# A change to a kernel

A Trainium2 kernel in raw Bass. Each change is traced through the code before it is run; then its result is given, and at the end why.

## The inputs

From the reference program:

~~~python
D_MODEL = 2048
BATCH = 1
SEQ = 256
DEPTH = 1
CTX_LEN = 256
GRID_W = 64
ATTN_HEADS = 8
ATTN_HEAD_DIM = 64
ATTN_VALUE_DIM = 2 * ATTN_HEAD_DIM
ATTN_WIDTH = ATTN_HEADS * ATTN_VALUE_DIM
QK_WIDTH = 2 * ATTN_HEADS * ATTN_HEAD_DIM
ROPE_THETA = 10000.0
Q_BLOCK = 128
POOL_WINDOWS = (2, 4, 8, 16)
POOL_GROUPS = len(POOL_WINDOWS)
POOL_WIDTH = D_MODEL // 2
POOL_GROUP_DIM = POOL_WIDTH // POOL_GROUPS
N_BRANCHES = 2
D_FF = 4 * D_MODEL
EPS = 1e-6
Q_OFF = 0
K_OFF = Q_OFF + QK_WIDTH
V_OFF = K_OFF + QK_WIDTH
P_OFF = V_OFF + ATTN_WIDTH
G_OFF = P_OFF + POOL_WIDTH
IN_WIDTH = G_OFF + N_BRANCHES * D_MODEL
DEPTH_2 = 2
N_MIXERS = 3
HEAD_DIM = 64
ROPE_DIM = HEAD_DIM // 4
ROPE_THETA_2 = 500000.0
NORM_EPS = 1e-5
A_HEADS = D_MODEL // HEAD_DIM
A_KV_HEADS = A_HEADS // 8
A_GROUP = A_HEADS // A_KV_HEADS
A_WIDTH = A_HEADS * HEAD_DIM
A_KV_WIDTH = A_KV_HEADS * HEAD_DIM
A_IN = 2 * A_WIDTH + 2 * A_KV_WIDTH
A_WINDOW = 128
A_QBLOCK = 128
B_HEADS = D_MODEL // HEAD_DIM
def setup_inputs(seed=0):
    out = dict(first_inputs(seed))
    for name, value in second_inputs(seed + 1).items():
        if name != "x":
            out[name + "_2"] = value
    return out
def setup_inputs(seed=0):
    import zlib
    import numpy as np
    out = dict(_drawn_inputs(seed))
    spreads = {}
    factors = {'q_norm_w': 4.414,
     'k_norm_w': 3.638,
     'lambda_q1': 8.0,
     'lambda_q2': 3.935,
     'norm_w_2': 8.0,
     'final_norm_w_2': 2.784,
     'a_sinks_2': 8.0,
     'b_cmp_k_pos_2': 8.0,
     'b_cmp_k_w1_2': 3.632,
     'b_cmp_k_w2_2': 3.637,
     'b_cmp_v_pos_2': 6.603}
    for name, (base, spread) in spreads.items():
        noise = np.random.default_rng([zlib.crc32(name.encode()), seed]).standard_normal(out[name].shape)
        drawn = base * np.exp(spread * noise) if base else spread * noise
        out[name] = __import__('jax').numpy.asarray(drawn.astype(out[name].dtype))
    for name, factor in factors.items():
        out[name] = (out[name] * factor).astype(out[name].dtype)
    return out
~~~

## The kernel

This version passes the check below. Parts that the changes do not touch are left out, as marked.

~~~python
from contextlib import ExitStack
import concourse.bass as bass
import concourse.mybir as mybir
import numpy as np
F32, F32R, I32 = mybir.dt.float32, mybir.dt.float32r, mybir.dt.int32
ACT = mybir.ActivationFunctionType
ALU = mybir.AluOpType
AX = mybir.AxisListType
P = 128
D = 2048
KT = D // P
NW = 512
UK = 4
L = 256
T = L // P
HEADS1, VD = 8, 128
W1 = 1024
EPS1, EPS2 = 1e-6, 1e-5
LAM_INIT = 0.8 - 0.6
HD = 64
KVG = 4
# ... lines 22 to 29 left out
UNIT, GROUP = {}, {}
UNITS = _g = 0
for _name, _nu, _ng in PHASES:
    UNIT[_name], GROUP[_name] = UNITS, _g
# ... lines 34 to 41 left out
RMS = {"rows": 0, "att1": 4, "mlp": 28, "a": 29, "b": 30, "final": 31}
# ... lines 43 to 54 left out
    before = sum(tiles[:n]) // 2
# ... lines 56 to 58 left out
def dit_kernel(nc, a, out):
    ctx = ExitStack()
    sb = lambda n, s, d=F32: ctx.enter_context(nc.sbuf_tensor(n, s, d))
    sem = lambda n: ctx.enter_context(nc.semaphore(n))
# ... lines 63 to 76 left out
    res3, rows3 = v3(res, D), v3(rows, D)
# ... lines 78 to 85 left out
    silu_c = sb("silu_c", [P, 2, KT])
    mean, rstd, neghalf = sb("mean", [P, 12]), sb("rstd", [P, 12]), sb("neghalf", [P, 12])
# ... lines 88 to 102 left out
    junk = big[:, 4096:6144]
# ... lines 104 to 126 left out
    hid = v3(rows[:, 0:2048], W1)
    q2, z2 = v3(big[:, 0:4096], D), v3(big[:, 4096:8192], D)
# ... lines 129 to 135 left out
    kTw = z2[0:HD, 0, 0:1024]
    kdup = z2[:, 0, 1024:2048].rearrange("p (t g n) -> p t g n", t=T, g=KVG)
    kcT = z2[:, 1, 0:1024]
    cmpv = z2[0:NC, 1, 0:256]
    cmpk_g, cmpv_g = cols1[0:HD, 0:NC], modcol[0:NC, :]
    v_g = z2[:, 1, 256:512].rearrange("p (w t n) -> p w t n", w=2, t=T)
    blkT = z2[:, 1, 1024:1984].rearrange("p (l g c) -> p l g c", l=16, g=KVG)
    w1c = v3(rows, 256)
    w2c = qkv[:, 8192:8448].rearrange("p (w k n) -> p w k n", w=2, k=2)
    hx, hy, hz = sm[0:60, 0, :], sm[0:60, 1, :], sm[0:60, 2, :]
    hT = v3(qkv[:, 6144 + 768:6144 + 888], 60)
    rope_t = [qkv[:, 8448 + 128 * n:8448 + 128 * (n + 1)] for n in range(4)]
    causal, windowed = tab[:, 0:384], tab[:, 384:640]
# ... lines 149 to 154 stand in the diff
    sm_b = [sm_a[0], [sm3[h // 4][:, h % 4, :] for h in range(HG)]]
    otmp = z2[:, 1, 512:1024]
    fin_w = big[:, 0:2048]
    acc = ctx.enter_context(nc.psum_tensor("acc", [P, 4, NW], F32))
    turn = ctx.enter_context(nc.psum_tensor("turn", [P, 2, NW], F32))
# ... lines 160 to 162 left out
    raw_in = [sem(f"raw_in{i}") for i in range(4)]
    hi_ready, lo_ready = sem("hi_ready"), sem("lo_ready")
    units_used = sem("units_used")
    acc_freed = sem("acc_freed")
    turned = sem("turned")
    hi_rounded, xt_ready = sem("hi_rounded"), sem("xt_ready")
    act_chain, dve_chain = sem("act_chain"), sem("dve_chain")
# ... lines 170 to 176 stand in the diff
    pe_passed, act_passed, dve_passed, pool_passed = (sem(n) for n in ("pe_passed", "act_passed", "dve_passed", "pool_passed"))
    lam_sum, half_set = sem("lam_sum"), sem("half_set")
    pool_in, pooled, pooled_copied = sem("pool_in"), sem("pooled"), sem("pooled_copied")
    slab_ready, slab_turned, slabT_ready = sem("slab_ready"), sem("slab_turned"), sem("slabT_ready")
# ... lines 181 to 187 stand in the diff
    probs_turned, out2, out2_taken = (sem(n) for n in ("probs_turned", "out2", "out2_taken"))
    probsT_ready = sem("probsT_act"), sem("probsT_dve")
    cmp_w_in, dup_ready, cmp_turned, cmp_copied, blk_ready, hid_ready = (sem(n) for n in (
        "cmp_w_in", "dup_ready", "cmp_turned", "cmp_copied", "blk_ready", "hid_ready"))
    gelu_x, gelu_arg, gelu_tanh, gelu_done, hT_turned, hT_ready, cmp_out, cmp_stored = (sem(n) for n in (
        "gelu_x", "gelu_arg", "gelu_tanh", "gelu_done", "hT_turned", "hT_ready", "cmp_out", "cmp_stored"))
    gate_ready, values_ready, gated, fin_in, out_sent = sem("gate_ready"), sem("values_ready"), sem("gated"), sem("fin_in"), sem("out_sent")
# ... lines 195 to 197 left out
    def chained(eng, signal):
        count = [0, 0]
        def link(ins, i=None):
            count[0] += 1
            ins.then_inc(signal, 1)
            eng.wait_ge(signal, plus(count[0], count[1], i))
        def looped(per, turns):
            count[1] = per
            start = count[0]
            def end():
                assert count[0] - start == per, (count[0] - start, per)
                count[0], count[1] = start + per * turns, 0
# ... lines 210 to 213 left out
    def _(sp):
        def load(u, src, i=None, per=0):
            if not (u < 4 and i is None):
                sp.wait_ge(lo_ready, plus(2 * (u - 3), 2 * per, i))
            sp.dma_start(raw[:, u % 4], src.rearrange("(k p) n -> p k n", p=P)).then_inc(raw_in[u % 4], 16)
# ... lines 219 to 224 left out
        with sp.Fori(1, 8) as j:
            for k in range(4):
                sp.wait_ge(lo_ready, 8 * j + 2 * (k - 3))
# ... lines 228 to 235 left out
        for half, c0 in ((0, 2 * D), (1, 5 * D)):
            with sp.Fori(0, 2) as j:
                for k in range(4):
                    up = (a["w_a_up"], a["w_b_up"])[k // 2]
                    u = UNIT["up"] + 24 * half + 3 * k
                    load(u, up[(k % 2) * 512:(k % 2 + 1) * 512, bass.ds(half * W1 + j * NW, NW)], j, 12)
                    for n in range(2):
                        m = 2 * k + n
                        load(u + 1 + n, a["w_mod"][(m % 4) * 512:(m % 4 + 1) * 512,
                                                   bass.ds(c0 + j * W1 + (m // 4) * NW, NW)], j, 12)
        column_blocks("wo", a["w_o"], 0, 4)
        with sp.Fori(0, 8) as e:
            for n in range(2):
                for k in range(4):
                    load(UNIT["mlp"] + 4 * n + k,
                         a["w_ff1"][k * 512:(k + 1) * 512, bass.ds(e * W1 + n * NW, NW)], e, 16)
            for n in range(4):
                for k in range(2):
                    load(UNIT["mlp"] + 8 + 2 * n + k,
                         a["w_ff2"][bass.ds(e * W1 + k * 512, 512), n * NW:(n + 1) * NW], e, 16)
        column_blocks("a_in", a["a_w_in"], 0, 5)
        column_blocks("a_z", a["a_w_in"], 0, 4, c0=D + 2 * KVG * HD)
        column_blocks("a_out", a["a_w_out"], 0, 4)
        column_blocks("b_att", a["b_w_in"], 0, 4, c0=D)
# ... lines 260 to 268 stand in the diff
        pool.dma_start(rows3, a["ctx"].rearrange("(t p) n -> p t n", p=P)).then_inc(rows_in, 16)
        pool.dma_start(res3, a["x"].rearrange("(t p) n -> p t n", p=P)).then_inc(rows_in, 16)
        small = [
            (sel[:, :], a["c_sel"]),
            (vec2[V_NORM1:V_NORM2, :], a["norm_attn_w"].rearrange("(r n) -> r n", n=P)),
# ... lines 274 to 285 left out
        for dst, src in small:
            slow = {"allow_slow_non_contiguous": True} if dst.dtype == I32 else {}
            pool.dma_start(dst, src, **slow).then_inc(params_in, 16)
        pool.wait_ge(half_set, 1)
        def root(n, width, i=None, per=0):
            pool.wait_ge(mean_ready, plus(n + 1, per, i))
            pool.tensor_tensor(rstd[:, 0:width], mean[:, 0:width], neghalf[:, 0:width], ALU.pow).then_inc(rstd_ready, 1)
# ... lines 293 to 305 left out
        pool.dma_start(ga_b, a["b_mod"][2 * D:3 * D].partition_broadcast(P)).then_inc(bias_in, 16)
        pool.dma_start(gm_b, a["b_mod"][5 * D:6 * D].partition_broadcast(P)).then_inc(bias_in, 16)
        pool.dma_start(tab[:, 0:672], a["c_masks"]).then_inc(masks_in, 16)
        pool.wait_ge(acc_freed, GROUP["wo"])
        pool.dma_start(res3, a["x"].rearrange("(t p) n -> p t n", p=P)).then_inc(x_in, 16)
        root(RMS["mlp"], 2)
        root(RMS["a"], 2)
        def queries(n, g):
            apart(pool, q_turned, 1 + plus(4 * n, 4, g), pool_passed)
            pool.tensor_copy(qs, q2[:, :, bass.ds(g * NW, NW)]).then_inc(qs_ready, 1)
        pool.wait_ge(roped, 1)
        with pool.Fori(0, KVG) as g:
            queries(0, g)
            apart(pool, out2, 2 + plus(4 * ROUND_A, 8, g), pool_passed)
            pool.tensor_copy(v_g[:, 0], kv_a[:, :, bass.ds(256 + g * HD, HD)]).then_inc(values_ready, 1)
# ... lines 321 to 340 left out
        pool.dma_start(fin_w, a["final_norm_w"].partition_broadcast(P)).then_inc(fin_in, 16)
        root(RMS["final"], 2)
    @block.scalar
    def _(act):
        for signal in (head_sq, exp1):
            act.sem_inc(signal, 1)
        link, looped = chained(act, act_chain)
        def split_halves(first, n, i=None, per=0):
            for k, half in ((h // 2, h % 2) for h in range(first, first + n)):
                if k < UNITS:
                    if half == 0:
                        act.wait_ge(raw_in[k % 4], plus(16 * (k // 4 + 1), 4 * per, i))
                    if k >= 2:
                        act.wait_ge(units_used, plus(2 * k - 3 + half, 2 * per, i))
                    on = slice(half * UK // 2, (half + 1) * UK // 2)
                    act.activation(whi[:, k % 2, on], raw[:, k % 4, on], ACT.Copy).then_inc(hi_ready, 1)
        def split(u, n, i=None, per=0):
            split_halves(2 * u, 2 * n, i, per)
# ... lines 359 to 361 left out
        def group_done(last, i=None, per=0):
            act.wait_ge(units_used, plus(2 * last + 2, 2 * per, i))
        def banks(g):
            return acc[:, 2 * (g % 2):2 * (g % 2) + 2, :]
        def build(g, k, dst, scale=None, shift=None, i=None, per=0):
# ... lines 367 to 369 left out
            if scale is None:
                act.activation(out2, bank, ACT.Copy).then_inc(hi_rounded, 1)
# ... lines 372 to 375 left out
            else:
# ... lines 377 to 382 left out
                act.activation(out2, mtmp[:, g % 2, :], ACT.Copy).then_inc(hi_rounded, 1)
# ... lines 384 to 388 left out
        act.activation(cols1[:, :], aux[:, 0, 0:P], ACT.Copy).then_inc(cols_ready, 1)
        act.wait_ge(cols_ready, 1)
        act.activation(silu_c[:, :, :].rearrange("p c k -> p (c k)"), cols1[:, 96:128], ACT.Silu).then_inc(silu_exp, 1)
        split(0, 2)
        u0 = UNIT["mod1"]
        act.wait_ge(rows_in, 32)
        with act.Fori(0, 4) as i:
            act.activation(junk, arena[:, bass.ds(i * D, D)], ACT.Square, accum_out=lam[:, 6:7]).then_inc(sumsq_ready, 1)
            for n in range(2):
# ... lines 398 to 401 left out
                act.activation(modrow1[0:4, n, :], acc[0:4, 2 * n, :], ACT.Copy).then_inc(acc_freed, 1)
        act.wait_ge(setup_turned, 2)
        act.activation(cols2[:, :], aux[:, 0, 0:V_END], ACT.Copy).then_inc(cols_ready, 1)
# ... lines 405 to 412 left out
        u0 = UNIT["ctx"]
        with act.Fori(0, 2) as i:
            for n in range(2):
                split(u0 + 4 * n + 2, 4, i, 8)
                group_done(u0 + 4 * n + 3, i, 8)
                act.activation(kv_out[:, i, 2:4, n * NW:(n + 1) * NW], banks(n), ACT.Copy).then_inc(acc_freed, 1)
        for g in range(8):
            build(BUILD["x"] + g, 2 * g, xhi, lambda k: scale_x[:, k:k + 1], lambda k: shift_x[:, k:k + 1])
        u0 = UNIT["in"]
        dst = [qk6[:, 0:2, :], qk6[:, 2:4, :], v1[:, 0:2, :], u_rows]
        for g in range(8):
# ... lines 424 to 427 left out
            act.activation(dst[g // 2][:, :, (g % 2) * NW:(g % 2 + 1) * NW], banks(g), ACT.Copy).then_inc(acc_freed, 1)
# ... lines 429 to 432 left out
        u0, g0 = UNIT["att"], GROUP["att"]
        with act.Fori(0, HEADS1) as h:
            act.wait_ge(slab_turned, 1 + (h + 1))
            act.activation(slabT, aux_flat[:, 0:768], ACT.Copy).then_inc(slabT_ready, 1)
# ... lines 437 to 442 left out
            def copy_probs(t):
                act.wait_ge(attn_turned, plus(t + 1, T, h))
                act.activation(probT, aux[:, 0, :], ACT.Copy).then_inc(attnT_ready, 1)
            def copy_output(t):
                act.wait_ge(head_out, plus(t + 1, T, h))
                act.activation(orow[:, t, :], aux[:, 1, 0:VD], ACT.Copy).then_inc(head_sq, 1)
# ... lines 449 to 457 left out
            group_done(u0 + 6, h, 8)
            act.activation(gates[:, :, bass.ds(h * NW, NW)], banks(0), ACT.Tanh, scale=0.5).then_inc(acc_freed, 1)
            act.wait_ge(modcol_ready, 1 + plus(4, 1, h))
            group_done(u0 + 7, h, 8)
            act.activation(modrow2[0:4, :], acc[0:4, 2, :], ACT.Copy).then_inc(modrow_ready, 1)
# ... lines 463 to 468 left out
        u0 = UNIT["up"]
        with act.Fori(0, 4) as i:
            split(u0 + 2, 6, i, 12)
            for n in range(2):
                if n == 0:
                    act.wait_ge(modcol_ready, 1 + plus(12, 1, i))
                group_done(u0 + 5 + 6 * n, i, 12)
                act.activation(modrow3[0:4, n, :], turn[0:4, n, :], ACT.Copy).then_inc(modrow_ready, 1)
# ... lines 477 to 484 stand in the diff
            def relu(n):
                group_done(u0 + 4 * n + 3, e, 16)
                act.activation(hid[:, :, n * NW:(n + 1) * NW], banks(n), ACT.Relu).then_inc(acc_freed, 1)
            def hidden(g):
                build(b0 + g, 2 * g, hhi, i=e, per=4)
# ... lines 490 to 505 left out
        def mean_squares():
            for t in range(T):
                act.activation(rows3[:, t], res3[:, t], ACT.Square, accum_out=lam[:, 6 + t:7 + t]).then_inc(sumsq_ready, 1)
# ... lines 509 to 517 left out
        u0 = UNIT["a_in"]
        for g in range(4):
# ... lines 520 to 528 left out
            if g == 0:
                act.wait_ge(norm_ready, 1)
            scaled(q2[:, :, g * NW:(g + 1) * NW], banks(g), ACT.Copy, norm_q).then_inc(acc_freed, 1)
        split_halves(2 * (u0 + 18), 8)
        group_done(u0 + 16 + 3)
        scaled(kv_a, banks(0), ACT.Copy, norm).then_inc(acc_freed, 1)
        def turn_keys(n, dst):
            act.wait_ge(kT_turned, n + 1)
            act.activation(dst, turn_flat[0:HD, :], ACT.Copy).then_inc(kT_ready, 1)
# ... lines 538 to 553 left out
        def copy_probs(r, g, per, p, keys):
# ... lines 555 to 557 left out
            act.activation(pT[0:n, p % 2, 0:w], turn[0:n, p % 2, 0:w], ACT.Copy).then_inc(probsT_ready[0], 1)
# ... lines 559 to 567 left out
        def gate(u0, g):
            apart(act, units_used, plus(2 * u0 + 8, 8, g), act_passed)
            scaled(q2[:, :, bass.ds(g * NW, NW)], banks(1), ACT.Tanh, norm_half).then_inc(gate_ready, 1)
# ... lines 571 to 582 left out
        u0, g0 = UNIT["b_att"], GROUP["b_att"]
        for n in range(4):
# ... lines 585 to 593 left out
            if n == 0:
                act.wait_ge(norm_ready, 2)
            if n < 3:
                scaled(kv6[:, :, n * NW:(n + 1) * NW], banks(g0 + n), ACT.Copy, norm).then_inc(acc_freed, 1)
            else:
                scaled(gate_b, banks(g0 + 3)[:, :, 0:B_GATES], ACT.Sigmoid, norm).then_inc(acc_freed, 1)
        def step(kind, n):
            if kind == "turn":
                act.wait_ge(cmp_turned, n + 1)
                act.activation(kcT, turn_flat, ACT.Copy).then_inc(cmp_copied, 1)
            elif kind == "hidden":
                act.wait_ge(hid_ready, n + 1)
                act.activation(hx, aux[0:60, 0, 0:256], ACT.Copy).then_inc(gelu_x, 1)
                act.wait_ge(gelu_arg, n + 1)
                act.activation(hy, hy, ACT.Tanh, scale=0.7978845608028654).then_inc(gelu_tanh, 1)
            elif kind == "turn_hidden":
                act.wait_ge(hT_turned, n + 1)
                act.activation(hT, v3(aux[:, 1, 0:120], 60), ACT.Copy).then_inc(hT_ready, 1)
            elif kind == "out":
                act.wait_ge(cmp_out, n + 1)
                if n == 0:
                    act.activation(cmpk[:, :], aux[0:HD, 0, 0:60], ACT.Copy).then_inc(cmp_stored, 1)
                else:
                    act.activation(cmpv, aux[0:NC, 0, 0:256], ACT.Copy).then_inc(cmp_stored, 1)
            else:
                turn_keys(n, (kTs, kTw)[n - 1])
        for u in range(16):
# ... lines 621 to 623 left out
            if u % 4 == 3:
                group_done(u0 + 16 + u)
                scaled(q2[:, :, u // 4 * NW:(u // 4 + 1) * NW], banks(g0 + u // 4), ACT.Copy, norm_q).then_inc(acc_freed, 1)
        with act.Fori(0, KVG) as g:
            queries(4, g, "b_z")
            rounds(ROUND_B, KEYS_B, g, sm_b, "b_z")
# ... lines 630 to 638 stand in the diff
            dve.sem_inc(signal, n)
        link, looped = chained(dve, dve_chain)
        bc = lambda ap, shape: ap.to_broadcast(shape)
        def split_halves(first, n, i=None, per=0):
            for k, half in ((h // 2, h % 2) for h in range(first, first + n)):
                if k < UNITS:
                    on = slice(half * UK // 2, (half + 1) * UK // 2)
                    dve.wait_ge(hi_ready, plus(2 * k + 1 + half, 2 * per, i))
                    dve.tensor_tensor(wlo[:, k % 2, on], raw[:, k % 4, on], whi[:, k % 2, on].bitcast(F32), ALU.subtract)\
                       .then_inc(lo_ready, 1)
        def split(u, n, i=None, per=0):
            split_halves(2 * u, 2 * n, i, per)
# ... lines 651 to 653 left out
        def group_done(last, i=None, per=0):
            dve.wait_ge(units_used, plus(2 * last + 2, 2 * per, i))
        def banks(g):
            return acc[:, 2 * (g % 2):2 * (g % 2) + 2, :]
        def build(g, k, hi, lo, scale=None, shift=False, i=None, per=0):
# ... lines 659 to 663 left out
            elif scale is None:
                dve.tensor_tensor(flat(lo), bank, flat(hi).bitcast(F32), ALU.subtract).then_inc(xt_ready, 1)
            else:
                for n in range(2):
                    ins = dve.scalar_tensor_tensor(lo[:, k + n, :], bank[:, n * L:(n + 1) * L], scale(k + n),
                                                   hi[:, k + n, :].bitcast(F32), ALU.mult, ALU.subtract)
                ins.then_inc(xt_ready, 1)
        def left_operand_of_conditions():
            sc = silu_c[:, :, :].rearrange("p c k -> p k c")
# ... lines 673 to 688 stand in the diff
        u0 = UNIT["mod1"]
        with dve.Fori(0, 4) as i:
            end = looped(0, 4)
            split(u0 + 2, 4, i, 8)
            dve.wait_ge(sumsq_ready, i + 1)
            dve.tensor_scalar(mean[:, 0:1], lam[:, 6:7], 1.0 / D, EPS1, ALU.mult, ALU.add).then_inc(mean_ready, 1)
            split(u0 + 6, 2, i, 8)
            dve.wait_ge(rstd_ready, i + 1)
            part = arena[:, bass.ds(i * D, D)]
            dve.tensor_scalar(part, part, rstd[:, 0:1], None, ALU.mult).then_inc(normed, 1)
            split(u0 + 8, 2, i, 8)
            dve.wait_ge(modcol_ready, 1 + (i + 1))
            dve.tensor_copy(modcol[:, bass.ds(i * 16, 16)], aux[:, 1, 0:16]).then_inc(modcol_taken, 1)
# ... lines 702 to 705 left out
        for c, (sc, sh) in enumerate(((scale_x, shift_x), (scale_ctx, shift_ctx))):
            link(dve.tensor_tensor(sc[:, :], mc[:, c, 16:32], cols1[:, 16:32], ALU.add))
            ins = dve.scalar_tensor_tensor(sc[:, :], sc[:, :], 1.0, cols2[:, V_NORM1:V_NORM1 + KT], ALU.add, ALU.mult)
            link(ins)
            ins = dve.tensor_tensor(sh[:, :], mc[:, c, 0:16], cols1[:, 0:16], ALU.add)
# ... lines 711 to 733 left out
        for part in (6.28125, 0.0019350051879882812, 3.0199159819567e-07):
# ... lines 735 to 738 left out
        dve.tensor_scalar(angk, angk, -1.0, float(np.float32(np.pi / 2)), ALU.mult, ALU.add).then_inc(sin_arg, 1)
# ... lines 740 to 750 left out
        def prepare(h, i, root):
            src = qk6[:, :, bass.ds(h * P, P)]
            link(dve.tensor_tensor(slab2, src, src, ALU.mult), i)
            link(dve.tensor_reduce(mean[:, 0:12], slab2.rearrange("p s (c d) -> p (s c) d", c=2), AX.X, ALU.add), i)
            dve.tensor_scalar(mean[:, 0:12], mean[:, 0:12], 1.0 / HD, EPS1, ALU.mult, ALU.add).then_inc(mean_ready, 1)
            dve.wait_ge(rstd_ready, root)
# ... lines 757 to 765 left out
            dve.tensor_tensor(slab, slab, slab2, ALU.add).then_inc(slab_ready, 1)
        prepare(0, None, RMS["att1"] + 1)
        u0 = UNIT["att"]
        def head(h, i, last=False):
# ... lines 770 to 778 left out
            def output(t):
# ... lines 780 to 783 left out
                dve.tensor_scalar(mean[:, 0:1], mean[:, 0:1], 1.0 / VD, EPS1, ALU.mult, ALU.add).then_inc(mean_ready, 1)
                dve.wait_ge(rstd_ready, plus(root, 3, h))
# ... lines 786 to 803 left out
            dve.tensor_copy(modcol[:, bass.ds(h * 8, 8)], acc[:, 3, 0:8]).then_inc(modcol_taken, 1)
# ... lines 805 to 816 left out
        dve.tensor_tensor(shift_x[:, :], mc[:, 0, 0:16], cols1[:, 48:64], ALU.add).then_inc(cond_ready, 1)
        dve.wait_ge(bias_in, 32)
        for half, gate in enumerate((ga_b, gm_b)):
            u0 = UNIT["up"] + 24 * half
            with dve.Fori(0, 2) as i:
                end = looped(1, 2)
                split(u0 + 2, 10, i, 12)
                group_done(u0 + 9, i, 12)
                cols = bass.ds(half * W1 + i * NW, NW)
                for n, (dst, g) in enumerate(((upa, cols), (upb, bass.ds(D + half * W1 + i * NW, NW)))):
                    for t in range(T):
                        ins = dve.scalar_tensor_tensor(dst[:, t, :], gates[:, t, g], 1.0, acc[:, 2 * n + t, :], ALU.add, ALU.mult)
                    ins.then_inc(acc_freed, 1) if n == 0 else link(ins, i)
                dve.tensor_tensor(rows3[:, :, cols], upa, upb, ALU.add).then_inc(acc_freed, 1)
                split(u0 + 12, 2, i, 12)
                dve.wait_ge(modcol_ready, 1 + plus(13 + 2 * half, 1, i))
                part = gate[:, bass.ds(i * W1, W1)]
                dve.tensor_tensor(part, aux_flat, part, ALU.add).then_inc(modcol_taken, 1)
# ... lines 835 to 837 left out
        dve.wait_ge(x_in, 16)
        u0, g0 = UNIT["wo"], GROUP["wo"]
        with dve.Fori(0, 2) as i:
            end = looped(2, 2)
            for n in range(2):
                split(u0 + 4 * n + 2, 4, i, 8)
                group_done(u0 + 4 * n + 3, i, 8)
                cols = bass.ds(i * W1 + n * NW, NW)
# ... lines 846 to 853 stand in the diff
        link(dve.memset(yacc, 0.0))
        norm_a = lambda k: cols2[:, V_NORM_A + k:V_NORM_A + k + 1]
        norm_b = lambda k: cols2[:, V_NORM_B + k:V_NORM_B + k + 1]
        def quarter(e, u0, g0, b0, s0, last=False):
            def square(n):
                dve.wait_ge(acc_freed, plus(g0 + n + 1, 6, e))
                part = hid[:, :, n * NW:(n + 1) * NW]
                dve.tensor_tensor(part, part, part, ALU.mult).then_inc(squared, 1)
# ... lines 862 to 873 left out
            for n in range(4):
# ... lines 875 to 879 left out
                group_done(u0 + 9 + 2 * n, e, 16)
                cols = slice(n * NW, (n + 1) * NW)
                part = yacc[:, :, cols]
                dve.tensor_tensor(part, banks(n), part, ALU.add).then_inc(acc_freed, 1)
                if last:
                    dve.wait_ge(acc_freed, g0 + 2 + n + 1)
# ... lines 886 to 892 stand in the diff
            dve.tensor_scalar(norm_q[:, :], rstd[:, 0:T], HD ** -0.5, None, ALU.mult)
            dve.tensor_scalar(norm_half[:, :], rstd[:, 0:T], 0.5, None, ALU.mult).then_inc(norm_ready, 1)
        with dve.Fori(0, 7) as e:
            quarter(e, UNIT["mlp"], GROUP["mlp"], BUILD["hidden"], 0)
        quarter(None, UNIT["mlp"] + 7 * 16, GROUP["mlp"] + 7 * 6, BUILD["hidden"] + 7 * 4, 14, last=True)
# ... lines 898 to 900 left out
        norms(1, RMS["a"])
        split(UNIT["a_in"] + 3, 3)
        def rotate(x, n_heads, i=None):
            x1, x2 = x[:, :, :, 0:ROT], x[:, :, :, ROT:2 * ROT]
            shape = [P, T, n_heads, ROT]
            cos, sin = (bc(w[:, :, :].unsqueeze(2), shape) for w in (ropc, rops))
            tmp = [r[:, 0:T * n_heads * ROT].rearrange("p (t h d) -> p t h d", t=T, d=ROT) for r in rope_t]
            for dst, src, w in ((tmp[0], x1, cos), (tmp[1], x2, sin), (tmp[2], x2, cos), (tmp[3], x1, sin)):
                ins = dve.tensor_tensor(dst, src, w, ALU.mult)
            link(ins, i)
            dve.tensor_tensor(x1, tmp[0], tmp[1], ALU.subtract)
            ins = dve.tensor_tensor(x2, tmp[2], tmp[3], ALU.add)
            return ins
        heads_of = lambda x, n: x.rearrange("p t (h d) -> p t h d", h=n)
        with dve.Fori(0, 4) as i:
            end = looped(2, 4)
            dve.wait_ge(acc_freed, GROUP["a_in"] + 1 + i)
# ... lines 918 to 920 left out
        dve.wait_ge(acc_freed, GROUP["a_z"])
        rotate(heads_of(kv_a[:, :, 0:256], KVG), KVG).then_inc(roped, 1)
        def maxima(r, g, per, sm, keys, mask, pairs):
            for p in pairs:
                apart(dve, scores2, plus(4 * r + p + 1, 4 * per, g), dve_passed)
                for h in (2 * p, 2 * p + 1):
                    ins = dve.tensor_tensor_reduce(out=sm[r % 2][h][:, 0:keys], in0=acc[:, p % 2, (h % 2) * L:(h % 2) * L + keys],
                                                   in1=mask, scale=1.0, scalar=3 * NEG, op0=ALU.add, op1=ALU.max,
                                                   accum_out=m8[:, r % 2, h:h + 1])
                ins.then_inc(masked2, 1)
        def less_maxima(r, g, per, sink, any_key):
# ... lines 932 to 938 left out
            if sink:
                dve.wait_ge(max2, plus(r + 1, per, g))
                dve.tensor_tensor(sk[:, r % 2, :], top, sinks[:, bass.ds(g * HG, HG)], ALU.add).then_inc(sink_arg, 1)
# ... lines 942 to 946 left out
        def outputs(r, g, per, t, sink, any_key, gate):
# ... lines 948 to 959 left out
            dst = rows3[:, t, bass.ds(g * NW, NW)]
            w = bc(total.unsqueeze(2), [P, HG, HD])
            if not gate:
                dve.tensor_tensor(dst.rearrange("p (h d) -> p h d", h=HG), o, w, ALU.mult).then_inc(out2_taken, 1)
# ... lines 964 to 967 left out
        def rounds(r0, kinds, g, sm, name, sink=False):
# ... lines 969 to 987 left out
            cols = bass.ds(g * NW, NW)
            dve.wait_ge(gate_ready, plus(GATES_BEFORE[name] + 1, 1, g))
            dve.scalar_tensor_tensor(q2[:, :, cols], q2[:, :, cols], 1.0, banks(1), ALU.add, ALU.mult).then_inc(acc_freed, 1)
            dve.wait_ge(acc_freed, plus(GROUP[name] + 1, 1, g))
            dve.wait_ge(out2_taken, 2 + plus(r0 + per, per, g))
            for t in range(T):
                ins = dve.scalar_tensor_tensor(rows3[:, t, cols], rows3[:, t, cols], norm[:, t:t + 1], q2[:, t, cols],
# ... lines 995 to 997 left out
        with dve.Fori(0, KVG) as g:
            end = looped(6, KVG)
            rounds(ROUND_A, [(P, causal[:, 0:P], 0, None, None), (L, windowed, 1, None, None)], g, sm_a, "a_z",
                   sink=True)
# ... lines 1002 to 1015 stand in the diff
                for g in (u // 4 * 2 - 2, u // 4 * 2 - 1):
                    build(BUILD["b"] + g, 2 * g, xhi, xlo, norm_b)
            if u % 4 == 3:
                n = u // 4
                group_done(UNIT["a_out"] + u)
                part = res3[:, :, n * NW:(n + 1) * NW]
                dve.tensor_tensor(part, banks(GROUP["a_out"] + n), part, ALU.add).then_inc(acc_freed, 1)
# ... lines 1023 to 1025 left out
        norms(2, RMS["b"])
        split(UNIT["b_att"] + 3, 3)
        with dve.Fori(0, 3) as i:
            split(UNIT["b_att"] + 6, 4, i, 4)
        def twice(n):
            src = kv6[:, :, n * 256:(n + 1) * 256].rearrange("p t (g d) -> p t g d", g=KVG)
            dve.tensor_copy(kdup[:, :, :, 0:HD], src)
            dve.tensor_copy(kdup[:, :, :, HD:P], src).then_inc(dup_ready, 1)
        def step(kind, n):
            if kind == "turn":
                dve.wait_ge(cmp_copied, n + 1)
                pos = cols2[:, V_KPOS + 16 * n:V_KPOS + 16 * n + 16]
                for half in range(2):
# ... lines 1039 to 1054 left out
        dve.wait_ge(acc_freed, GROUP["b_att"] + 3)
# ... lines 1056 to 1059 left out
        for u in range(16):
# ... lines 1061 to 1063 left out
            if u % 4 == 3:
                dve.wait_ge(acc_freed, GROUP["b_att"] + 5 + u // 4)
                ins = rotate(heads_of(q2[:, :, u // 4 * NW:(u // 4 + 1) * NW], HG), HG)
                link(ins) if u < 15 else ins.then_inc(roped, 1)
        with dve.Fori(0, KVG) as g:
            end = looped(20, KVG)
            kinds = []
            for t in range(T):
                mask = causal[:, 0:P] if t == 0 else causal[:, P:3 * P]
                kinds += [(NC, cmp_mask[:, NC * t:NC * t + NC], t, cmp_any[:, t:t + 1], 0),
                          ((t + 1) * P, mask, t, None, 1), ((t + 1) * P, mask, t, None, 2)]
            rounds(ROUND_B, kinds, g, sm_b, "b_z")
# ... lines 1076 to 1092 stand in the diff
            pe.sem_inc(signal, n)
        def multiply(u, k, k_units, bank0, k_first=0, hi=xhi, lo=xlo, i=None, per=0, width=NW, tiles=range(UK)):
            for kk in tiles:
                if kk % 2 == 0:
                    pe.wait_ge(lo_ready, plus(2 * u + 1 + kk // 2, 2 * per, i))
                kt = k_first + UK * k + kk
                w_hi, w_lo = whi[:, u % 2, kk, 0:width], wlo[:, u % 2, kk, 0:width]
                for t in range(T):
                    bank = acc[:, bank0 + t, 0:width]
                    tok = slice(t * P, (t + 1) * P)
# ... lines 1103 to 1108 left out
        def product(u0, g, k_units, k_first=0, hi=xhi, lo=xlo, built=None, i=None, per=0, g_count=0, g_per=0, width=NW):
# ... lines 1110 to 1132 left out
        def turn_rows(name, src, pairs=range(8), i=None, per=0, ready=None):
            for g in pairs:
                n = (BUILD[name] if name in BUILD else name) + g
                if ready is not None:
                    ready(g)
                if n >= 2:
                    pe.wait_ge(xt_ready, plus(n - 1, per, i))
                for k in range(2):
                    for t in range(T):
                        mm = pe.transpose(turn[:, n % 2, k * L + t * P:k * L + (t + 1) * P],
                                          src[:, t, (2 * g + k) * P:(2 * g + k + 1) * P], ident[:, :])
                mm.then_inc(turned, 1)
        def built(name, i=None, per=0):
            return lambda k: pe.wait_ge(xt_ready, plus(BUILD[name] + 2 * k + 2, per, i))
        def groups(name, turns, first=0, build=None, i_width=2):
# ... lines 1148 to 1163 left out
        pe.wait_ge(normed, 4)
# ... lines 1165 to 1169 left out
        pe.wait_ge(acc_freed, GROUP["att"])
# ... lines 1171 to 1180 left out
        u0, g0 = UNIT["att"], GROUP["att"]
        with pe.Fori(0, HEADS1) as h:
            def fill(k):
                if k == 0:
                    pe.wait_ge(acc_freed, plus(g0, 1, h))
# ... lines 1186 to 1239 left out
        pe.wait_ge(acc_freed, GROUP["up"])
        u0, g0 = UNIT["up"], GROUP["up"]
        with pe.Fori(0, 4) as i:
            for k in range(4):
                if k % 2 == 0:
                    pe.wait_ge(acc_freed, plus(g0 + k // 2 - 1, 2, i))
# ... lines 1246 to 1252 left out
            pe.wait_ge(modcol_taken, 1 + plus(12, 1, i))
            for n in range(2):
                mm = pe.matmul(aux[:, n, :], sel[0:4, 0:P], modrow3[0:4, n, :], start=True, stop=True)
            mm.then_inc(modcol_ready, 1)
        pe.wait_ge(acc_freed, GROUP["wo"])
# ... lines 1258 to 1265 stand in the diff
                turn_rows(b0, hid, pairs, i=e, per=4,
                          ready=lambda g: pe.wait_ge(squared, plus(s0 + g // 2 + 1, 2, e)))
            product(u0, 0, 4, built=built("mlp"), i=e, per=16, g_count=g0, g_per=6)
            pe.wait_ge(acc_freed, plus(g0, 6, e))
# ... lines 1270 to 1273 left out
            pe.wait_ge(acc_freed, plus(g0 + 1, 6, e))
# ... lines 1275 to 1281 left out
            for n in range(1, 4):
                pe.wait_ge(acc_freed, plus(g0 + 1 + n, 6, e))
                for k in range(2):
                    multiply(u0 + 8 + 2 * n + k, k, 2, 2 * (n % 2), 0, hhi, hlo, e, 16)
                    if last and k == 0:
                        turn_rows("a", res3, (2 * n - 2, 2 * n - 1), ready=lambda g: pe.wait_ge(res_done, g // 2 + 1))
# ... lines 1288 to 1290 left out
        u0, g0 = UNIT["a_in"], GROUP["a_in"]
        for g in range(2):
            pe.wait_ge(acc_freed, g0 + g - 1)
            for k in range(4):
# ... lines 1295 to 1297 left out
                if g == 0 and k == 0:
                    turn_rows("a", res3, (6, 7), ready=lambda g: pe.wait_ge(res_done, 4))
# ... lines 1300 to 1375 left out
        def filler(name, g):
            done = [0]
            def fill(part, n):
                for _ in range(FILLS[name][part][n]):
                    k, kk = divmod(done[0], UK)
                    done[0] += 1
                    if k == 0 and kk == 0:
                        pe.wait_ge(acc_freed, plus(GROUP[name], 1, g))
# ... lines 1384 to 1397 left out
        u0, g0 = UNIT["a_out"], GROUP["a_out"]
        through = lambda g: pe.wait_ge(acc_freed, g0 + g // 2 + 1)
        for n in range(4):
            pe.wait_ge(acc_freed, g0 + n - 1)
# ... lines 1402 to 1407 left out
        u0, g1 = UNIT["b_att"], GROUP["b_att"]
# ... lines 1409 to 1416 left out
        g0 = g1
# ... lines 1418 to 1452 left out
        for u in range(16):
            if u % 4 == 0:
                pe.wait_ge(acc_freed, g0 + 4 + u // 4 - 1)
# ... lines 1456 to 1471 left out
        groups("b_out", 2, build="b_o")
    ctx.close()
def shape_constants():
# ... lines 1475 to 1486 left out
    half = HD // 2
# ... lines 1488 to 1537 left out
~~~

## The check

Each version is built for the chip and then run in the instruction-level simulator with its race detector on. The run must end, and the outputs must be finite and agree with the reference within bounds. A version can fail by a data race, a semaphore race, a deadlock, NaN or inf, wrong values, a read of memory that it has not written, or a refusal by the build. The simulator fills memory that was never written with NaN and refuses most reads of bytes that still belong to an earlier tile. The race detector takes semaphore waits and drains, with what follows from them, as order. Queue order serves between TensorE's matmuls and transposes, except in the row-tile case below; on another engine it does not order a compute instruction's write after an earlier compute instruction's read, whatever the distance. It also counts as data races, when nothing orders them, two engines on one PSUM bank and 32-partition quadrant, reads included; two matmuls from different row tiles of one tiling mode into one bank and quadrant; and two Pool instructions in which different Q7 cores both read or both write the same 16 partitions, the cores being counted from each operand's start partition. A wait on an engine's compute instruction covers its earlier compute instructions. Most reads of SBUF or PSUM bytes last written under another tensor's name are refused, padding included.

## Change 1, to the kernel above

~~~diff
--- before.py
+++ after.py
@@ -149,6 +149,7 @@
     cmp_mask, cmp_any = tab[:, 640:670], tab[:, 670:672]
     sk = silu_c[:, :, 0:8]
     norm, norm_q, norm_half = (silu_c[:, 0, 8 + T * n:8 + T * n + T] for n in range(3))
+    sq_part = silu_c[:, 1, 8:16].rearrange("p (t n) -> p t n", t=T)
     sm2 = v3(qkv[:, 1024:3072], L)
     sm_a = [[x[:, h, :] for h in range(HG)] for x in (sm, sm2)]
     sm3 = v3(z2[:, 0, 1024:2048], L), v3(z2[:, 1, 1024:2048], L)
@@ -170,7 +171,7 @@
     params_in, setup_turned, cols_ready = sem("params_in"), sem("setup_turned"), sem("cols_ready")
     silu_exp, modw_ready = sem("silu_exp"), sem("modw_ready")
     sumsq_ready, mean_ready, rstd_ready = sem("sumsq_ready"), sem("mean_ready"), sem("rstd_ready")
-    normed = sem("normed")
+    normed, normed_act = sem("normed"), sem("normed_act")
     modcol_ready, modcol_taken = sem("modcol_ready"), sem("modcol_taken")
     modrow_ready, bias_in, c_in, rows_in = sem("modrow_ready"), sem("bias_in"), sem("c_in"), sem("rows_in")
     cond_ready, lam_done, sin_arg, sin_done = sem("cond_ready"), sem("lam_done"), sem("sin_arg"), sem("sin_done")
@@ -181,7 +182,8 @@
     scores1, max1, exp1, attn1 = sem("scores1"), sem("max1"), sem("exp1"), sem("attn1")
     attn_turned, attnT_ready, head_out, head_done = sem("attn_turned"), sem("attnT_ready"), sem("head_out"), sem("head_done")
     head_sq = sem("head_sq")
-    x_in, squared, res_done, norm_ready, norm_done = (sem(n) for n in ("x_in", "squared", "res_done", "norm_ready", "norm_done"))
+    x_in, squared, res_done, norm_ready = (sem(n) for n in ("x_in", "squared", "res_done", "norm_ready"))
+    weighted, final_act, final_dve = sem("weighted"), sem("final_act"), sem("final_dve")
     masks_in, roped, kT_turned, kT_ready = sem("masks_in"), sem("roped"), sem("kT_turned"), sem("kT_ready")
     qs_ready, q_turned, qT_ready = sem("qs_ready"), sem("q_turned"), sem("qT_ready")
     scores2, masked2, max2, exp2, sink_arg, sink_exp = (sem(n) for n in ("scores2", "masked2", "max2", "exp2", "sink_arg", "sink_exp"))
@@ -260,9 +262,12 @@
         column_blocks("b_att", a["b_w_in"], 16, 4)
         column_blocks("b_z", a["b_w_in"], 0, 4, c0=D + 6 * KVG * HD + B_GATES)
         column_blocks("b_out", a["b_w_out"], 0, 4)
-        sp.wait_ge(norm_done, 1)
-        sp.dma_start(out.rearrange("(t p) n -> p t n", p=P), rows3).then_inc(out_sent, 16)
-        sp.wait_ge(out_sent, 16)
+        for half in range(2):
+            for t, through in enumerate((final_act, final_dve)):
+                cols = slice(half * W1, (half + 1) * W1)
+                sp.wait_ge(through, half + 1)
+                sp.dma_start(out[t * P:(t + 1) * P, cols], rows3[:, t, cols]).then_inc(out_sent, 16)
+        sp.wait_ge(out_sent, 64)
     @block.gpsimd
     def _(pool):
         pool.memset(neghalf[:, :], -0.5).then_inc(half_set, 1)
@@ -477,8 +482,19 @@
                 split(u0 + 8 + 4 * n, 4 - 2 * n, i, 12)
         for g in range(8):
             build(BUILD["mix"] + g, 2 * g, xhi, lambda k: 0.5)
-        with act.Fori(0, 4) as i:
-            split(UNIT["wo"] + 2, 4, i, 4)
+        def squares(n, group, junk):
+            act.wait_ge(acc_freed, group + 1)
+            cols = slice(n * NW, (n + 1) * NW)
+            for t in range(T):
+                act.activation(junk[:, t, cols], res3[:, t, cols], ACT.Square, accum_out=sq_part[:, t, n:n + 1])\
+                   .then_inc(sumsq_ready, 1)
+        for n in range(4):
+            split(UNIT["wo"] + 4 * n + 2, 4)
+            squares(n, GROUP["wo"] + n, rows3)
+        act.wait_ge(rstd_ready, RMS["mlp"] + 1)
+        for n in range(4):
+            cols = slice(n * NW, (n + 1) * NW)
+            act.activation(rows3[:, 0, cols], res3[:, 0, cols], ACT.Copy, scale=rstd[:, 0:1]).then_inc(normed_act, 1)
         for g in range(8):
             build(BUILD["mlp"] + g, 2 * g, xhi, lambda k: scale_x[:, k:k + 1], lambda k: shift_x[:, k:k + 1])
         def quarter(e, u0, b0, last=False):
@@ -630,9 +646,14 @@
             gate(UNIT["b_z"], g)
         for g in range(8):
             build(BUILD["b_o"] + g, 2 * g, xhi, lambda k: 0.5)
-        with act.Fori(0, 3) as i:
-            split(UNIT["b_out"] + 2, 4, i, 4)
-        split(UNIT["b_out"] + 14, 2)
+        for n in range(4):
+            split(UNIT["b_out"] + 4 * n + 2, 4)
+            squares(n, GROUP["b_out"] + n, z2)
+        act.wait_ge(rstd_ready, RMS["final"] + 1)
+        act.wait_ge(weighted, 1)
+        for half in range(2):
+            part = rows3[:, 0, half * W1:(half + 1) * W1]
+            act.activation(part, part, ACT.Copy, scale=rstd[:, 0:1]).then_inc(final_act, 1)
     @block.vector
     def _(dve):
         for signal, n in ((modcol_taken, 1), (masked2, 4), (out2_taken, 2)):
@@ -673,16 +694,10 @@
             dve.memset(cflat[:, 4 * KT:].bitcast(F32), 0.0)
             link(dve.tensor_copy(cvec[:, :, 0:2], sc))
             dve.tensor_tensor(cvec[:, :, 2:4], sc, cvec[:, :, 0:2].bitcast(F32), ALU.subtract).then_inc(modw_ready, 1)
-        def rms_rows(n, eps, dst, src, width):
-            for t in range(T):
-                ins = dve.tensor_tensor_reduce(out=dst[:, t], in0=src[:, t], in1=src[:, t], scale=1.0, scalar=0.0,
-                                               op0=ALU.mult, op1=ALU.add, accum_out=mean[:, t:t + 1])
-            link(ins)
-            dve.tensor_scalar(mean[:, 0:T], mean[:, 0:T], 1.0 / width, eps, ALU.mult, ALU.add).then_inc(mean_ready, 1)
-            dve.wait_ge(rstd_ready, n + 1)
-            for t in range(T):
-                ins = dve.tensor_scalar(dst[:, t], src[:, t], rstd[:, t:t + 1], None, ALU.mult)
-            return ins
+        def mean_of_blocks(sums, eps):
+            dve.wait_ge(sumsq_ready, sums)
+            link(dve.tensor_reduce(mean[:, 0:T], sq_part, AX.X, ALU.add))
+            dve.tensor_scalar(mean[:, 0:T], mean[:, 0:T], 1.0 / D, eps, ALU.mult, ALU.add).then_inc(mean_ready, 1)
         dve.wait_ge(silu_exp, 1)
         left_operand_of_conditions()
         split(0, 2)
@@ -846,8 +861,11 @@
                 link(dve.tensor_tensor(mtmp, banks(n), bc(ga_b[:, cols].unsqueeze(1), [P, T, NW]), ALU.mult), i)
                 dve.tensor_tensor(res3[:, :, cols], res3[:, :, cols], mtmp, ALU.add).then_inc(acc_freed, 1)
             end()
-        dve.wait_ge(acc_freed, GROUP["mlp"])
-        rms_rows(RMS["mlp"], EPS1, rows3, res3, D).then_inc(normed, 1)
+        mean_of_blocks(4 + 4 * T, EPS1)
+        dve.wait_ge(rstd_ready, RMS["mlp"] + 1)
+        for n in range(4):
+            cols = slice(n * NW, (n + 1) * NW)
+            dve.tensor_scalar(rows3[:, 1, cols], res3[:, 1, cols], rstd[:, 1:2], None, ALU.mult).then_inc(normed, 1)
         for g in range(8):
             build(BUILD["mlp"] + g, 2 * g, xhi, xlo, shift=True)
         dve.wait_ge(xt_ready, BUILD["hidden"])
@@ -886,7 +904,7 @@
                     link(dve.tensor_tensor(part, part, bc(gm_b[:, cols].unsqueeze(1), [P, T, NW]), ALU.mult))
                     dve.tensor_tensor(res3[:, :, cols], res3[:, :, cols], part, ALU.add).then_inc(res_done, 1)
         def norms(n, root):
-            dve.wait_ge(sumsq_ready, 4 + T * n)
+            dve.wait_ge(sumsq_ready, 4 + 4 * T + T * n)
             dve.tensor_scalar(mean[:, 0:T], lam[:, 6:8], 1.0 / D, EPS2, ALU.mult, ALU.add).then_inc(mean_ready, 1)
             dve.wait_ge(rstd_ready, root + 1)
             dve.tensor_copy(norm[:, :], rstd[:, 0:T])
@@ -1002,14 +1020,6 @@
             end()
         for g in range(8):
             build(BUILD["a_o"] + g, 2 * g, ghi, glo, lambda k: 0.5)
-        def residual(name, turns):
-            u0, g0 = UNIT[name], GROUP[name]
-            with dve.Fori(0, turns) as i:
-                for n in range(2):
-                    split(u0 + 4 * n + 2, 4, i, 8)
-                    group_done(u0 + 4 * n + 3, i, 8)
-                    part = res3[:, :, bass.ds(i * W1 + n * NW, NW)]
-                    dve.tensor_tensor(part, banks(g0 + n), part, ALU.add).then_inc(acc_freed, 1)
         for u in range(16):
             split(UNIT["a_out"] + u + 2, 1)
             if u >= 4 and u % 4 == 1:
@@ -1076,17 +1086,21 @@
             end()
         for g in range(8):
             build(BUILD["b_o"] + g, 2 * g, xhi, xlo, lambda k: 0.5)
-        residual("b_out", 1)
-        u0, g0 = UNIT["b_out"], GROUP["b_out"]
-        for n in (2, 3):
-            split(u0 + 4 * n + 2, 4)
-            group_done(u0 + 4 * n + 3)
-            part = res3[:, :, n * NW:(n + 1) * NW]
-            dve.tensor_tensor(part, banks(g0 + n), part, ALU.add).then_inc(acc_freed, 1)
-        dve.wait_ge(acc_freed, g0 + 4)
-        link(rms_rows(RMS["final"], EPS2, rows3, res3, D))
         dve.wait_ge(fin_in, 16)
-        dve.tensor_tensor(rows3, rows3, bc(fin_w.unsqueeze(1), [P, T, D]), ALU.mult).then_inc(norm_done, 1)
+        for n in range(4):
+            split(UNIT["b_out"] + 4 * n + 2, 4)
+            group_done(UNIT["b_out"] + 4 * n + 3)
+            cols = slice(n * NW, (n + 1) * NW)
+            dve.tensor_tensor(res3[:, :, cols], banks(GROUP["b_out"] + n), res3[:, :, cols], ALU.add).then_inc(acc_freed, 1)
+            dve.wait_ge(acc_freed, GROUP["b_out"] + n + 1)
+            ins = dve.tensor_tensor(rows3[:, :, cols], res3[:, :, cols], bc(fin_w[:, cols].unsqueeze(1), [P, T, NW]), ALU.mult)
+        ins.then_inc(weighted, 1)
+        mean_of_blocks(4 + 10 * T, EPS2)
+        dve.wait_ge(weighted, 1)
+        dve.wait_ge(rstd_ready, RMS["final"] + 1)
+        for half in range(2):
+            part = rows3[:, 1, half * W1:(half + 1) * W1]
+            dve.tensor_scalar(part, part, rstd[:, 1:2], None, ALU.mult).then_inc(final_dve, 1)
     @block.tensor
     def _(pe):
         for signal, n in ((modcol_ready, 1), (slab_turned, 1), (out2, 2), (q_turned, 1)):
@@ -1258,8 +1272,10 @@
         turn_rows("mix", rows3)
         groups("wo", 2, build="mix")
         pe.wait_ge(cond_ready, 2)
-        pe.wait_ge(normed, 5)
-        turn_rows("mlp", rows3)
+        def normed_rows(g):
+            pe.wait_ge(normed_act, g // 2 + 1)
+            pe.wait_ge(normed, 4 + g // 2 + 1)
+        turn_rows("mlp", rows3, ready=normed_rows)
         u0, g0 = UNIT["mlp"], GROUP["mlp"]
         def quarter(e, u0, g0, b0, s0, last=False):
             def hidden(pairs):
~~~

### Trace

1. Hunks in order.
 - `sq_part` names `silu_c[:, 1, 8:16]` as [P, 2, 4].
 - Semaphores: `normed_act`, `weighted`, `final_act`, `final_dve` are new and `norm_done` goes.
 - SP: four output DMAs replace one, with a final wait of 64.
 - ACT, wo: the loop is unrolled with `squares` into `rows3`, then ACT scales `rows3[:, 0]`.
 - ACT, b_out: unrolled with `squares` into `z2`, then ACT scales `rows3[:, 0]` in two halves.
 - DVE: `rms_rows` becomes `mean_of_blocks`; DVE scales `rows3[:, 1]`; `norms` waits 4T higher; `residual` is removed; b_out is one loop that also writes `rows3 = res3 * fin_w`.
 - PE: `turn_rows("mlp", ...)` waits per pair.

2. `sq_part` space. `silu_c` is [P, 2, 16]. `sk` takes columns 0:8 of both rows. `norm`, `norm_q`, `norm_half` take row 0, columns 8:14. `sq_part` takes row 1, columns 8:16, so no printed view overlaps it. Its eight values split as t=2, n=4, and `sq_part[:, t, n:n+1]` is [P, 1]. The early reader is `left_operand_of_conditions`, whose result reaches ACT through PE long before wo. Every slot is written before the reduce reads it.

3. `sumsq_ready` totals. mod1 gives 4. wo gives 4 blocks × T=2, reaching 12, and `mean_of_blocks(4 + 4 * T)` waits 12. `norms(1)` waits 4+8+2=14, `norms(2)` waits 16. b_out adds 8, reaching 24, and `4 + 10 * T` is 24. Every increment is by ACT, so no two engines can meet one wait.

4. Does ACT stall the weight pipeline in wo? For n=0 ACT splits units 2..5, then waits `acc_freed >= GROUP["wo"] + 1`. Group 0 uses units 0..3. Unit 5 needs unit 3 consumed, which PE can do from already split units. DVE runs the same splits, then `group_done(u0 + 3)`, then increments `acc_freed`. For n=2 ACT has units up to 13 and group 2 needs 8..11. For n=3 it has units up to 17, the last two being mlp's first. The unrolled set equals the old `Fori(0, 4)` set. No cycle arises.

5. Is res3 ready when ACT squares it? The increment is on `dve.tensor_tensor(res3[:, :, cols], res3[:, :, cols], mtmp, ALU.add).then_inc(acc_freed, 1)`, the write itself. The printed wo increments come only from DVE, in block order. So the wait names block n exactly.

6. Can ACT's junk write hit `rows3` while PE still transposes "mix"? `turn_rows("mix", rows3)` is issued whole before `groups("wo", ...)`, and group 0 contracts all sixteen K tiles. DVE waits for that group's matmuls, which covers earlier PE instructions; DVE then releases ACT. Could `mtmp`, which DVE writes during wo, lie in `rows`? Its allocation is left out, but the mlp build writes `mtmp` while later `rows3` columns are still being transposed, so it cannot share those bytes.

7. Normalisation. ACT waits `rstd_ready >= 29`, that is `RMS["mlp"] + 1`. That follows Pool's `root`, which waits 29 on `mean_ready`, which follows `sumsq_ready` 12. ACT's overwrite of its own junk is therefore ordered by semaphores, not by queue. DVE overwrites junk in `rows3[:, 1]` after the same 12. The removed `dve.wait_ge(acc_freed, GROUP["mlp"])` ordered DVE's res3 reads after its writes; ACT waited for `acc_freed` wo+4 before its last squares, so the chain still holds.

8. Reuse of `mean` and `rstd`. `tensor_reduce` into `mean` is linked before the in-place `tensor_scalar`. Root "a" rewrites `rstd` only after `norms(1)` has seen `sumsq_ready` 14. That wait covers the earlier ACT reads of `rstd[:, 0:1]`, and the `mean_ready` increment is a later DVE instruction than DVE's own reads.

9. PE. Pair g reads columns 256g..256g+255, which lie in block g//2. `normed_act` runs 1..4. `normed` starts at 4 from mod1 and runs 5..8; the wait is `4 + g // 2 + 1`. g=0 gets 1 and 5, g=4 gets 3 and 7, g=7 gets 4 and 8. All match.

10. b_out splits. n=3 asks for units 14..17; `if k < UNITS` drops 16 and 17, as the old DVE call with 4 already relied on. ACT's old total was units 2..15, the same.

11. `z2` as junk. It held `kTw`, `v_g`, `cmpv`, `sm3` and `otmp`. Block 0's matmuls come after the b_o transposes, which need the gated rows, so PE, DVE and Pool uses of those views lie before DVE's release of ACT. ACT's own earlier in-place work there was consumed by the same chain. The bytes belong to `big`, and `fin_w` is `big[:, 0:2048]`, disjoint from 4096:8192.

12. `fin_in` is now waited before b_out instead of at the end. Could Pool's `fin_w` DMA itself wait for a b_out block? Its guard is among left-out lines; the printed code shows only that the load precedes `root(RMS["final"], 2)`. No cycle is visible, though this point stays unproved.

13. `rows3` in b_out. DVE writes `rows3[:, :, cols]` after `group_done`, by which time all b_o transposes are finished. The res3 read follows `dve.wait_ge(acc_freed, GROUP["b_out"] + n + 1)`. The broadcast has the form used with `ga_b`, and both SBUF inputs span all partitions, so the quadrant hang of the Trainium skill's VectorE text does not apply.

14. `weighted` rises once on the n=3 product, covering earlier ones. ACT and DVE both wait for it and for `rstd_ready` 32, then scale t=0 and t=1 separately in place. The identical input and output avoid the shifted overlap that the VectorE text warns about.

15. Output. `final_act` and `final_dve` reach half+1 before each DMA; the four regions tile [256, 2048]. `out_sent` totals 4×16=64 and only the full count is awaited, as the Trainium skill's DMA text requires. Three more semaphores fit, by the visible list, in the 256 on the core, of which some are reserved.

16. Operands. `tensor_reduce` over [P, 2, 4] gives [P, 2]. ACT takes [P, 1] scales, and the ScalarE text allows pointer scales. Weight before rstd only changes rounding.

17. The riskiest new access is ACT's junk in `rows3` and `z2`; `act.wait_ge(acc_freed, group + 1)` closes it through DVE and PE. The one residue is the hidden guard of the `fin_w` load, where a deadlock is possible but nothing printed supports it. The forecast is a pass.

Verdict before the run: it passes the check (chance of passing: 86 in 100).

### Result

The version passed the check.

## Why change 1 passed

A near version deadlocked:

~~~text
DeadlockException: Deadlock detected!
simulate(): machine quiescent with 8 timeline(s) still parked — deadlock:
  The program has branches, so an instruction said to be still to come may never run.
  Core 0: DVE is stuck at I-5843 (TensorReduce, kernel.py:699): sumsq_ready (Sem118) is 24 and must be >= 28. Everything found on this core that adds to it has run; ACT I-3315 (Activation, kernel.py:489) is the last in program order.
  Core 0: PL is stuck at I-1120 (TensorTensor, kernel.py:297): mean_ready (Sem119) is 31 and must be >= 32. DVE I-5845 (TensorScalarPtr, kernel.py:700) would add 1, but comes 1 instruction after I-5843, where DVE is stuck.
[cut]
~~~

From that version to this one:

~~~diff
--- before.py
+++ after.py
@@ -1096,5 +1096,5 @@
             ins = dve.tensor_tensor(rows3[:, :, cols], res3[:, :, cols], bc(fin_w[:, cols].unsqueeze(1), [P, T, NW]), ALU.mult)
         ins.then_inc(weighted, 1)
-        mean_of_blocks(4 + 12 * T, EPS2)
+        mean_of_blocks(4 + 10 * T, EPS2)
         dve.wait_ge(weighted, 1)
         dve.wait_ge(rstd_ready, RMS["final"] + 1)
~~~

The change makes `sumsq_ready` serve per-block sums, so every later threshold on it moves. From the code: mod1 adds 4. The four wo blocks add T=2 each, giving 12, and `mean_of_blocks(4 + 4 * T, EPS1)` waits for 12. `mean_squares` adds 2 for each of the two `norms` calls. These now wait on `4 + 4 * T + T * n`, which is 14 and then 16. The b_out blocks add 8 more, giving 24, and `mean_of_blocks(4 + 10 * T, EPS2)` asks for exactly 24. Asking for less could let the reduce run before the last squares; asking for more never returns.

The near version shows the second case. Its only differing line has `4 + 12 * T`, which is 28. The message puts DVE at the TensorReduce I-5843 with `sumsq_ready` at 24 and "must be >= 28", and says that every increment found has run. Pool is stuck behind it at `mean_ready` 31, needing 32 for `root(RMS["final"], 2)`, because I-5845, the increment, comes after the stuck reduce.

The junk squares hold too: `act.wait_ge(acc_freed, group + 1)` follows DVE's write of that block of `res3`, which follows the group's matmuls and so the transposes that read the old rows.

On a chip. No chip run of this version is shown, and a pass in the simulator leaves that open.

The trace in hindsight. The forecast was right. Step 3 decided it: 4, 12, 14, 16 and 24 recount correctly, and the message confirms 24 as the final total.

Step 2's "no printed view overlaps it" is false: the early `silu_c[:, :, :]` views cover those columns. The same step then orders that early reader, so its conclusion stands.

Step 12 left the guard of the `fin_w` load open; the pass settles that the earlier `fin_in` wait does not deadlock in the simulator. Step 6 rested on left-out lines for where `mtmp` lies and who writes it, and step 11 in part for the uses of the `z2` views; the pass agrees with both.

To carry over. When a change adds increments to a semaphore that counts through the whole kernel, total the increments before each wait and compare every threshold, later untouched users included; a threshold above the total hangs.
